# A change to a kernel

A Trainium2 kernel in raw Bass. Each change is traced through the code before it is run; then its result is given, and at the end why.

## The inputs

From the reference program:

~~~python
D_MODEL = 1024
BATCH = 1
SEQ = 256
DEPTH = 1
DEC_BATCH = 8
DEC_SEQ = 1
PAST_LEN = 2048
PAGE_SIZE = 128
D_CONV = D_MODEL
CONV_W = 3
N_RET_HEADS = 4
RET_DK = D_MODEL // N_RET_HEADS
RET_DV = 2 * RET_DK
RET_QK = N_RET_HEADS * RET_DK
RET_VDIM = N_RET_HEADS * RET_DV
RET_CHUNK = 128
ROPE_BASE = 10000.0
N_EXPERTS = 32
TOP_K = 4
D_FF = D_MODEL
SWIGLU_ALPHA = 1.702
SWIGLU_LIMIT = 7.0
EXPERT_BLOCK = 128
NORM_EPS = 1e-5
SPLIT_WIDTHS = (D_CONV, D_CONV, D_CONV, RET_QK, RET_QK, RET_VDIM, RET_VDIM, D_MODEL, D_MODEL)
N_IN_COLS = sum(SPLIT_WIDTHS)
kernel_name = "hybrid_conv_retention_moe_step"
_drawn_inputs = setup_inputs
def setup_inputs(seed: int = 0) -> dict:
    key = jax.random.key(seed)
    ks = jax.random.split(key, 20)
    f32 = jnp.float32
    nrm = lambda k, s, sc: jax.random.normal(k, s, f32) * sc
    return {
        "x_prompt": nrm(ks[0], (BATCH, SEQ, D_MODEL), 1.0),
        "x_sample": nrm(ks[1], (DEC_BATCH, DEC_SEQ, D_MODEL), 1.0),
        "state_conv": nrm(ks[2], (DEPTH, DEC_BATCH, CONV_W - 1, D_CONV), 0.5),
        "state_ret": nrm(ks[3], (DEPTH, DEC_BATCH, N_RET_HEADS, RET_DK, RET_DV), 0.1),
        "norm1": 1.0 + nrm(ks[4], (DEPTH, D_MODEL), 0.02),
        "w_in": nrm(ks[5], (DEPTH, D_MODEL, N_IN_COLS), D_MODEL ** -0.5),
        "conv_w": nrm(ks[6], (DEPTH, CONV_W, D_CONV), CONV_W ** -0.5),
        "w_a": nrm(ks[7], (DEPTH, D_CONV, D_MODEL), D_CONV ** -0.5),
        "w_b": nrm(ks[8], (DEPTH, RET_VDIM, D_MODEL), RET_VDIM ** -0.5),
        "w_o": nrm(ks[9], (DEPTH, D_MODEL, D_MODEL), D_MODEL ** -0.5),
        "norm2": 1.0 + nrm(ks[10], (DEPTH, D_MODEL), 0.02),
        "w_router": nrm(ks[11], (DEPTH, D_MODEL, N_EXPERTS), D_MODEL ** -0.5),
        "b_router": nrm(ks[12], (DEPTH, N_EXPERTS), 0.01),
        "w_e1": nrm(ks[13], (DEPTH, N_EXPERTS, D_MODEL, 2 * D_FF), D_MODEL ** -0.5),
        "b_e1": nrm(ks[14], (DEPTH, N_EXPERTS, 2 * D_FF), 0.02),
        "w_e2": nrm(ks[15], (DEPTH, N_EXPERTS, D_FF, D_MODEL), D_FF ** -0.5),
        "b_e2": nrm(ks[16], (DEPTH, N_EXPERTS, D_MODEL), 0.02),
        "norm_f": 1.0 + nrm(ks[17], (D_MODEL,), 0.02),
    }
def setup_inputs(seed=0):
    import zlib
    import numpy as np
    out = dict(_drawn_inputs(seed))
    spreads = {}
    factors = {'b_router': 2.813, 'b_e1': 5.501, 'b_e2': 6.277, 'norm_f': 2.87}
    for name, (base, spread) in spreads.items():
        noise = np.random.default_rng([zlib.crc32(name.encode()), seed]).standard_normal(out[name].shape)
        drawn = base * np.exp(spread * noise) if base else spread * noise
        out[name] = __import__('jax').numpy.asarray(drawn.astype(out[name].dtype))
    for name, factor in factors.items():
        out[name] = (out[name] * factor).astype(out[name].dtype)
    return out
~~~

## The kernel

This version passes the check below. Parts that the changes do not touch are left out, as marked.

~~~python
import concourse.bass as bass
from concourse import mybir
from contextlib import ExitStack
import numpy as np
F32 = mybir.dt.float32
BF16 = mybir.dt.bfloat16
I32 = mybir.dt.int32
ALU = mybir.AluOpType
ACT = mybir.ActivationFunctionType
AX = mybir.AxisListType
D = 1024
LP = 256
NS = 8
T = LP + NS
TT = 3
ROWS = (128, 128, NS)
KD = D // 128
H = 4
DK = D // H
DV = 2 * DK
NV = DV // 128
PAST = 2048
E = 32
TOP = 4
SLOTS = 64
PAIRS = E // 2
MAX_ROUNDS = -(-T // SLOTS)
ALPHA = 1.702
LIMIT = 7.0
EPS = 1e-5
PRIMED = 1
ADDS = 5
ADD_BANKS = (3, 6, 7, 4, 2)
TURN_BANKS = (5, 3)
Y_BANKS = (4, 2)
ADD_TILES = ((0, 0), (0, 1), (1, 0), (1, 1))
TILE_ORDER = (2, 0, 1)
EARLY = 128 + NS
TURNED_AT = (0, EARLY, 128)
SPLITS = ((0, 2, 0, D), (0, 0, 0, D), (1, 2, 0, D), (1, 0, 0, D),
          (0, 1, 0, D // 2), (0, 1, D // 2, D), (1, 1, 0, D // 2), (1, 1, D // 2, D))
RANKED = 4096.0
NO_LOGIT = 3.0e38
RING = 12
CH = 2048
MIXER_CHUNKS = 5 * RING
W1_CHUNKS = 4
W2_CHUNKS = W1_CHUNKS // 2
W1_KS, W2_FS = KD // W1_CHUNKS, KD // W2_CHUNKS
PAIR_CHUNKS = 2 * (W1_CHUNKS + W2_CHUNKS)
WIDE = W1_KS * 2 * D
SLOT_CHUNKS = WIDE // CH
RING_SLOTS = RING // SLOT_CHUNKS
WIDE_SLOTS = RING_SLOTS + 2
FIRST_ORDER = (0, 1, 2, 3, 6, 4, 5, 7, 8, 9, 10, 11)
SECOND_ORDER = (0, 1, 2, 3, 4, 5, 6, 7, 10, 11, 8, 9)
FIRST_HALVES = (5, 7)
COUNTED = PAIR_CHUNKS - 4
QUARTERS = 4
QUARTER_BANKS = (2, 0, 1, 2)
EPS_SUM, LAST_SUM, REST_SUM = 3, 4, 5
SQUARES = 6
SPARE_PAIRS = 2
SPARE_PARTS = 5
RAW_PARTS = 4
SUMS_BEHIND = 5
RAW_KS = KD // RAW_PARTS
WARMING = 10
WHOLE_CHUNKS = PAIR_CHUNKS - 2
SCRATCH = 2048
ARENA = 21672
OPENED = 7 * 512
C_ID = 0
C_KDEC = C_ID + 128
C_SLOT = C_KDEC + 2 * H
C_THR = C_SLOT + SLOTS
C_PICK = C_THR + MAX_ROUNDS
C_COS = C_PICK + E + 2
C_SIN, C_COSK, C_SINK = C_COS + T, C_COS + 2 * T, C_COS + 3 * T
C_MASK = C_COS + 4 * T
N_CONST = C_MASK + H * LP
TABLE_PARTS = (0, C_COS, C_MASK, N_CONST)
W_CB, W_CC, W_CH, W_Q, W_K, W_V, W_G, W_GA, W_GB = (0, 1024, 2048, 3072, 4096, 5120, 7168, 9216, 10240)
R_STATE, R_CONV, R_NORM, R_NORM2, N_PAR = 0, 2 * NS, 2 * NS + 3, 2 * NS + 4, 2 * NS + 5
def gamma(h):
    return 1.0 - 2.0 ** (-5 - h)
def shape_constants():
# ... lines 88 to 90 left out
    inv = f(10000.0) ** (-np.linspace(0.0, 1.0, 128, dtype=f))
    ang = (pos[None, :] * inv[:, None]).astype(f)
    c[:, C_COS:C_COS + T] = np.cos(ang)
    c[:, C_SIN:C_SIN + T] = np.sin(ang)
# ... lines 95 to 98 left out
    for h in range(H):
        d = q[None, :] - p[:, None]
        c[:, C_MASK + h * LP:C_MASK + (h + 1) * LP] = np.where(d >= 0, gamma(h) ** np.maximum(d, 0), 0.0)
        for t in range(2):
# ... lines 103 to 109 left out
def rows_before():
    p = np.arange(128)
    return (p[:, None] < p[None, :]).astype(np.float32)
def mixer_parts():
    def columns(name, row, c, last):
        return [(name, row + 512 * half, c, last) for half in range(2)]
    for g in range(2):
        yield from columns("w_in", 0, W_Q + 512 * g, ("proj", ("q", g), 3))
# ... lines 118 to 130 left out
    for g in range(2):
        for half in range(2):
            yield from columns("w_b", D * half, 512 * g, ("proj", ("wb", g), 3))
    for g in range(2):
        yield from columns("w_o", 0, 512 * g, ("wo", 1, g))
def ring_position(pair, n):
    if pair < SPARE_PAIRS:
        return None if n >= WHOLE_CHUNKS else WHOLE_CHUNKS * pair + n
    return PAIR_CHUNKS * pair - 2 * SPARE_PAIRS + n
def is_wide(pair):
    return SPARE_PAIRS <= pair < PAIRS - 2
def slot_of(pair, n):
    return ring_position(pair, n) % WIDE_SLOTS
def round_of_fillings():
    count, nth = [0] * WIDE_SLOTS, {}
    for pair in range(PAIRS):
        for n in range(PAIR_CHUNKS):
            if ring_position(pair, n) is not None and (n % 2 == 0 or not is_wide(pair)):
                at = slot_of(pair, n)
                count[at] += 1
                nth[pair, n] = count[at]
    return nth, count
FILLING, ROUND_FILLINGS = round_of_fillings()
LOOP_FILLINGS = 2 * PAIR_CHUNKS // WIDE_SLOTS
assert all(FILLING[pair + 2, n] == FILLING[pair, n] + LOOP_FILLINGS
           for pair in range(SPARE_PAIRS, PAIRS - 3) for n in range(0, PAIR_CHUNKS, 2))
def laid_out_mixer(inputs):
    parts = [inputs[name][0, row:row + 512, c:c + 512].reshape(4, 128, 512).transpose(1, 0, 2)
             for name, row, c, _ in mixer_parts()]
    return np.ascontiguousarray(np.stack(parts)).reshape(MIXER_CHUNKS, 128, CH)
def laid_out_experts(inputs):
    w1 = np.asarray(inputs["w_e1"][0]).reshape(PAIRS, W1_CHUNKS, 2 * W1_KS, 128, 2 * D).transpose(0, 1, 3, 2, 4)
    w2 = np.asarray(inputs["w_e2"][0]).reshape(PAIRS, W2_CHUNKS, 2 * W2_FS, 128, D).transpose(0, 1, 3, 2, 4)
    out = np.empty((PAIRS, PAIR_CHUNKS // 2, 128, 2 * WIDE), np.float32)
    out[:, :W1_CHUNKS].reshape(w1.shape)[...] = w1
    out[:, W1_CHUNKS:].reshape(w2.shape)[...] = w2
    by_columns = w2[-1, -1].reshape(128, KD, 2, QUARTERS, 128).transpose(0, 3, 1, 2, 4)
    out[-1, -1].reshape(by_columns.shape)[...] = by_columns
    return out
def along_partitions(rows):
    return np.ascontiguousarray(rows.T.reshape(KD, 128, len(rows)).transpose(1, 0, 2))
def laid_out_rows(inputs):
    return along_partitions(np.concatenate((inputs["state_conv"][0].reshape(2 * NS, D), inputs["conv_w"][0],
                                            inputs["norm1"], inputs["norm2"])))
def laid_out_tail(inputs):
    p = np.arange(128)
    same_row = (p[:, None] % 32 == p[None, :] % 32).astype(np.float32)
    return np.concatenate([same_row, np.repeat(inputs["norm_f"].reshape(4, 256), 32, axis=0)], axis=1)
PROJ_BANKS = 3
RS_BANK, TURN_BANK, SUM_BANK = 3, 4, 5
FIRST_BANKS = (3, 4, 6, 7)
DEFERRED = (3,)
LATE = (0, 1, 2)
INSIDE = 2
LATE_WORDS = 2 * (INSIDE * DV + len(LATE) * DK)
LATE_PAIR = 3
LATE_BASE = 16
STEP_EVERY = 5.0
SUMMED = 4
VALUES_TO_STEP = 14.0
CONV_ORDER = (("cc", 0), ("ch", 0), ("cc", 1), ("cb", 0), ("ch", 1))
def mixer_order():
    main = []
    def proj(name, work=3.6):
        main.extend([(("proj", name, j), work) for j in range(4)])
# ... lines 196 to 248 left out
    at = {e: i for i, e in enumerate(order)}
# ... lines 250 to 255 left out
    count, plan = [0] * 8, {}
    def use(name, bank):
        count[bank] += 1
        plan[name] = (bank, count[bank])
# ... lines 260 to 296 left out
def build(nc, a, o):
# ... lines 298 to 300 left out
    with ctx:
        def sb(name, shape, dt=F32):
            return ctx.enter_context(nc.sbuf_tensor(name, shape, dt))
        def sem(name):
            return ctx.enter_context(nc.semaphore(name))
        ring = sb("ring", [128, RING, CH])
# ... lines 307 to 321 left out
        def view(at, *dims):
            n = int(np.prod(dims))
            assert at + n <= ARENA
            v = arena[:, at:at + n]
            if len(dims) == 2:
                v = v.rearrange("p (a b) -> p a b", a=dims[0])
            if len(dims) == 3:
                v = v.rearrange("p (a b c) -> p a b c", a=dims[0], b=dims[1])
            return v
# ... lines 331 to 353 left out
        S = [view(17480 + 1024 * n, 2, DV) for n in range(3)]
        vb = [view(20552 + 512 * n, DV) for n in range(2)]
        cc = view(8704, 4, T)
        U = view(9760, 4, T + 2)
# ... lines 358 to 380 left out
        P = view(2048, TT * 2 * SLOTS // 2).bitcast(BF16).rearrange("p (t s) -> p t s", s=SLOTS)
# ... lines 382 to 411 left out
        psum = [ctx.enter_context(nc.psum_tensor(f"bank{n}", [128, 512], F32)) for n in range(8)]
# ... lines 413 to 416 left out
        def mask(h, n):
            return cst[:, C_MASK + h * LP:C_MASK + h * LP + n]
        v_kept_dram = nc.dram_tensor("v_kept", (H, 128, 2, DV), F32, kind="Internal").ap()
        k_kept_dram = nc.dram_tensor("k_kept", (H, 128, 2, DK), F32, kind="Internal").ap()
        late_dram = nc.dram_tensor("late", (128, LATE_WORDS), F32, kind="Internal").ap()
        def v_dram_of(h):
            return late_dram[:, 2 * DV * h:2 * DV * (h + 1)].rearrange("p (t v) -> p t v", t=2) if h < INSIDE else v_kept_dram[h]
        def k_dram_of(h):
            at = 2 * INSIDE * DV + 2 * DK * h
            return late_dram[:, at:at + 2 * DK].rearrange("p (t k) -> p t k", t=2) if h in LATE else k_kept_dram[h]
        v_dram = nc.dram_tensor("v_decode", (H, NS, DV), F32, kind="Internal").ap()
        chunk = [sem(f"chunk{n}") for n in range(RING)]
        slot_in = [chunk[SLOT_CHUNKS * n] for n in range(RING_SLOTS)] + [sem("rT_slot_in"), sem("merged_slot_in")]
# ... lines 430 to 461 left out
        late_in, late_done, late_read, late_out = raw_in
# ... lines 463 to 472 left out
        half_used = sem("half_used")
# ... lines 474 to 487 left out
        def fill(pe, name):
            bank, n = plan[name]
            if n > 1:
                pe.wait_ge(emptied[bank], n - 1)
            return psum[bank]
        def fills(ins, name):
            ins.then_inc(filled[plan[name][0]], 1)
        def read(eng, name):
            bank, n = plan[name]
            eng.wait_ge(filled[bank], n)
            return psum[bank]
        def empties(ins, name):
            ins.then_inc(emptied[plan[name][0]], 1)
        def was_read(eng, name):
            bank, n = plan[name]
            eng.wait_ge(emptied[bank], n)
        def was_filled(eng, name):
            bank, n = plan[name]
            eng.wait_ge(filled[bank], n)
# ... lines 507 to 510 left out
        def quarter_is_done(eng, r, it, q):
            if q % 2 == 0:
                eng.wait_ge(quarter_done, 2 * r + q // 2 + 1)
            elif q == 1:
                eng.wait_ge(chunk_used, COUNTED * it + COUNTED)
            else:
                eng.wait_ge(down_done, 2 * it + 2)
        def bank_of_quarter(t, q):
            return psum[((6, 7), (4, 5))[t][q % 2]][:, 0:256]
        def bank_of_logits(t):
            return "last_logits" if t == 1 else "logits"
        w_mixer, w_pairs = a["w_mixer"], a["w_pairs"]
        @block.sync
        def _(sp):
            def load_tables(n):
                c = slice(TABLE_PARTS[n], TABLE_PARTS[n + 1])
                sp.dma_start(cst[:, c], a["tables"][:, c]).then_inc(cst_in[n], 16)
            mixer = [last for *_, last in mixer_parts()]
            assert len(mixer) == MIXER_CHUNKS
            def slot_free(n):
                was_filled(sp, mixer[n])
            def load_first(k):
                n, c = k // 4, slice(512 * (k % 4), 512 * (k % 4 + 1))
                sp.dma_start(ring[:, n, c], w_mixer[n][:, c]).then_inc(first_w[k], 16)
            sp.dma_start(par[:, :, :], a["rows"]).then_inc(par_in, 16)
# ... lines 536 to 559 left out
                    else:
                        sp.wait_ge(chunk_used, COUNTED * it + (2 * (W1_CHUNKS - 1) + (W2_CHUNKS - 1) * e + part + 1))
            def load_spare(pair, parts):
                src = w_pairs[pair, PAIR_CHUNKS // 2 - 1][:, WIDE:2 * WIDE]
                for part in parts:
                    if part < len(spare):
                        dst, c = spare[part], slice(D * part, D * (part + 1))
                    else:
                        at = D * len(spare) + 512 * (part - len(spare))
                        dst, c = (spare_low, spare_high)[part - len(spare)], slice(at, at + 512)
                    sp.dma_start(dst, src[:, c]).then_inc(spare_in, 16)
            def load_opened(pair):
                src = w_pairs[pair, WHOLE_CHUNKS // 2][:, 0:WIDE]
                sp.dma_start(opened[:, :], src[:, 0:OPENED]).then_inc(opened_in, 16)
                sp.dma_start(short[:, :], src[:, OPENED:WIDE]).then_inc(opened_in, 16)
            def load_pair(it, pair, number, fresh=False, r=None):
                def is_free(n):
                    position = ring_position(number, n)
                    if n >= WIDE_SLOTS:
                        used(it, n - WIDE_SLOTS)
                    elif number == 0:
                        if not fresh:
                            return
                        if n < RING_SLOTS:
                            for part in range(SLOT_CHUNKS):
                                slot_free(MIXER_CHUNKS - RING + SLOT_CHUNKS * n + part)
                        elif n == RING_SLOTS:
                            was_filled(sp, ("proj", ("wb", 1), 3))
                        else:
                            was_filled(sp, ("wo", 1, 1))
                            was_filled(sp, "logits")
                            was_filled(sp, "last_logits")
                    else:
                        before = position - WIDE_SLOTS - ring_position(number - 1, 0)
                        used(it - 1, before)
                for n in FIRST_ORDER if number == 0 else SECOND_ORDER if number == 1 else range(PAIR_CHUNKS):
                    src = w_pairs[bass.ds(pair, 1), n // 2].rearrange("o p n -> p (o n)")
                    mine = src[:, WIDE * (n % 2):WIDE * (n % 2 + 1)]
                    if ring_position(number, n) is None:
                        if number > 0:
                            used(it - 1, n)
                        if number > 0 or not fresh:
                            if n == WHOLE_CHUNKS:
                                if number == 0:
                                    sp.wait_ge(late_out, 16 * len(LATE) * r + LATE_BASE)
                                load_opened(number)
                            else:
                                load_spare(number, range(SPARE_PARTS))
                        continue
                    at = slot_of(number, n)
                    dst = slots[at]
                    if number == PAIRS - 1 and n >= PAIR_CHUNKS - 2 * W2_CHUNKS:
                        is_free(n)
                        mine_in = piece[n - (PAIR_CHUNKS - 2 * W2_CHUNKS)]
                        for f in range(W2_FS):
                            sp.dma_start(dst[:, D * f:D * (f + 1)], mine[:, D * f:D * (f + 1)])\
                                .then_inc(mine_in[f] if f < W2_FS - 1 else slot_in[at], 16)
                    elif not is_wide(number):
                        if number == 0 and fresh and n == WIDE_SLOTS:
                            sp.wait_ge(xn2_ready, 4)
                            load_spare(0, (2,))
                        if number == 0 and fresh and n in FIRST_HALVES:
                            for half in range(2):
                                if n == RING_SLOTS - 1 and half == 0:
                                    sp.wait_ge(half_used, 1)
                                elif n == RING_SLOTS - 1 or half == 0:
                                    was_filled(sp, ("wo", 1, 1))
                                else:
                                    is_free(n)
                                cols = slice(WIDE // 2 * half, WIDE // 2 * (half + 1))
                                sp.dma_start(dst[:, cols], mine[:, cols]).then_inc(slot_in[at], 16)
                            continue
                        is_free(n)
                        sp.dma_start(dst, mine).then_inc(slot_in[at], 16)
                        if number == 0 and fresh and n == 4:
                            was_filled(sp, ("hT", 2, 0))
                            sp.wait_ge(xn2_ready, 1)
                            sp.wait_ge(hs_ready, 4)
                            load_spare(0, (0,))
                    elif n % 2 == 0:
                        is_free(n + 1)
                        sp.dma_start(wide_slots[at // 2], src).then_inc(slot_in[at], 16)
            def load_tail(r):
                sp.wait_ge(late_done, 2 * len(LATE) * (r + 1) + LATE_BASE)
                sp.dma_start(tail, a["tail"]).then_inc(tail_in, 16)
                sp.dma_start(nfb, a["norm_f"].rearrange("(o n) -> o n", o=1).to_broadcast([128, D])).then_inc(tail_in, 16)
            def load_late(r):
                used(r * PAIRS + SPARE_PAIRS - 1, WHOLE_CHUNKS)
                sp.dma_start(opened[:, 0:LATE_WORDS], late_dram).then_inc(late_in, 16)
                used(r * PAIRS + SPARE_PAIRS - 1, PAIR_CHUNKS - 1)
                sp.dma_start(late_v[INSIDE], v_kept_dram[LATE[INSIDE]]).then_inc(late_in, 16)
            def store_late(r):
                sp.wait_ge(late_read, 2 * len(LATE) * (r + 1) + LATE_BASE)
                for i, h in enumerate(LATE):
                    sp.dma_start(o["ret_prompt"][0, 0, h].rearrange("(k p) v -> p k v", p=128), late_st[i]).then_inc(late_out, 16)
            def load_rest(r):
                for pair in range(1, 4):
                    load_pair(r * PAIRS + pair, pair, pair)
                    if pair == LATE_PAIR - 1:
                        load_late(r)
                with sp.Fori(2, PAIRS // 2 - 1) as two:
                    load_pair(r * PAIRS + two * 2, two * 2, 4)
                    load_pair(r * PAIRS + two * 2 + 1, two * 2 + 1, 5)
                load_tail(r)
                for pair in range(PAIRS - 2, PAIRS):
                    load_pair(r * PAIRS + pair, pair, pair)
                store_late(r)
            was_filled(sp, ("rsT", H - 1))
            sp.wait_ge(router_ready, 1)
            load_opened(0)
            sp.wait_ge(prepared, 1)
            load_spare(0, (1, 3, 4))
            load_pair(0, 0, 0, fresh=True)
            load_rest(0)
            sp.wait_ge(rounds_ready, 1)
            rounds = sp.value_load(rounds_i[0:1, 0:1], min_val=1, max_val=MAX_ROUNDS)
            with sp.If(rounds > 1):
                with sp.Fori(1, rounds) as r:
                    sp.wait_ge(down_done, 2 * PAIRS * r)
                    load_pair(r * PAIRS, 0, 0, r=r)
                    load_rest(r)
            sp.wait_ge(kept_read, 2 * len(DEFERRED))
            sp.dma_start(o["ret_prompt"][0, 0, DEFERRED[0]].rearrange("(k p) v -> p k v", p=128), st_kept[0]).then_inc(kept_out, 16)
            for t in range(2):
                sp.wait_ge(y_scaled, t + 1)
                if t == 0:
                    sp.wait_ge(y_last, 1)
                    sp.dma_start(o["y_prompt"][0, 0:128, :], hx[:, 0, :]).then_inc(y_out, 16)
                else:
                    sp.dma_start(y_by_quarter[:, :, 2:4, :], by_quarter[:, 1, :, 2:4, :]).then_inc(y_out, 16)
            sp.wait_ge(hs_out, 1)
            sp.wait_ge(late_out, 16 * len(LATE) * rounds + LATE_BASE)
            for j in range(2):
                sp.dma_start(o["y_sample"][:, 0, 256 * j:256 * (j + 1)], hs[32 * j:32 * j + NS, :]).then_inc(y_out, 16)
            sp.wait_ge(y_out, 16 * 7)
            sp.wait_ge(kept_out, 16 * len(DEFERRED))
        @block.gpsimd
        def _(pool):
# ... lines 698 to 708 left out
            def load(n):
                h, b = divmod(n, NS)
                if n >= 3:
                    pool.wait_ge(S_out[n % 3], 16 * (n // 3))
                    pool.wait_ge(S_read, n - 2)
                pool.dma_start(S[n % 3], src[b, h].rearrange("(k p) v -> p k v", p=128)).then_inc(S_in[n % 3], 16)
            def load_v(n):
                h, b = divmod(n, NS)
                if b == 0:
                    pool.wait_ge(vs_out[h % 2], 64 * (h // 2 + 1))
                if n >= 2:
                    pool.wait_ge(S_new, n - 1)
                pool.dma_start(vb[n % 2], v_dram[h, b:b + 1, :].to_broadcast([128, DV])).then_inc(vb_in[n % 2], 16)
# ... lines 722 to 738 left out
            for n in range(3):
                pool.wait_ge(S_out[n], 16 * len(range(n, total, 3)))
            pool.dma_start(hx[0:NS, 2, :], a["x_sample"][:, 0, :]).then_inc(x_in[2], 16)
            was_filled(pool, ("rs", H - 1))
# ... lines 743 to 760 left out
            def rest(i):
                part, t, lo, hi = SPLITS[i]
                n = ROWS[t]
                pool.wait_ge(part_ready, i + 1)
                is_part = xp[:, t, part, lo:hi] if t < 2 else sample_part[0:n, part, :]
                if part == 0:
                    src, dst = xn2[t][0:n, lo:hi], xn2[t][0:n, lo:hi]
                else:
                    src, dst = xn2[t][0:n, lo:hi], xp[:, t, 2, lo:hi] if t < 2 else sample_part[0:n, 2, :]
                    pool.wait_ge(rest_ready, SPLITS.index((0, t, lo, hi)) + 1)
                pool.tensor_tensor(dst, src, is_part, ALU.subtract).then_inc(rest_ready, 1)
            for i in range(4):
                rest(i)
# ... lines 774 to 801 left out
        def _(ac):
# ... lines 803 to 913 left out
            def norm2(t):
                n = ROWS[t]
                ac.activation(squares2[t][0:n, :], hx[0:n, t, :], ACT.Square, accum_out=stat[0:n, t:t + 1]).then_inc(sumsq2, 1)
                ac.wait_ge(mean2, TILE_ORDER.index(t) + 1)
                ac.activation(stat[:, 6 + t:7 + t], stat[:, 3 + t:4 + t], ACT.Sqrt).then_inc(root2, 1)
            def split(part, t, lo=0, hi=D):
                n = ROWS[t]
                if part == 0:
                    ac.wait_ge(xn2_ready, TILE_ORDER.index(t) + 1 + (1 if lo else 0))
                else:
                    ac.wait_ge(rest_ready, SPLITS.index((0, t, lo, hi)) + 1)
                dst = xp[:, t, part, lo:hi] if t < 2 else sample_part[0:n, part, :]
                ac.activation(dst, xn2[t][0:n, lo:hi], ACT.Copy).then_inc(part_ready, 1)
            use = ("wo", 2, 0)
            bank = read(ac, use)
# ... lines 929 to 956 left out
            def low_half(g):
                ac.wait_ge(gathered, 2 * g + (1 + PRIMED))
                ac.activation(xgT[:, 0:4, :], psum[6][:, :].rearrange("p (k s) -> p k s", k=4), ACT.Copy).then_inc(xg_lo, 1)
            def state_half(i, g):
                ac.activation(st_kept[i][:, g, :], read(ac, ("st", DEFERRED[i], g))[:, :], ACT.Copy).then_inc(kept_read, 1)
# ... lines 962 to 966 left out
            split(1, 1, D // 2, D)
            ac.wait_ge(rest_ready, len(SPLITS))
            state_half(0, 0)
            state_half(0, 1)
            ac.wait_ge(rounds_ready, 1)
            rounds = ac.value_load(rounds_i[0:1, 0:1], min_val=1, max_val=MAX_ROUNDS)
            def square(t, q):
                dst = unused_squares[2 * q + t] if q < 2 else squares3[:, 2 * (q - 2) + t, :]
                at = LAST_SUM if q == QUARTERS - 1 else q
                ac.activation(dst.rearrange("p (c n) -> p c n", c=2), by_quarter[:, t, :, q, :],
                              ACT.Square, scale=D ** -0.5, accum_out=sums3[:, t, at:at + 1]).then_inc(quarter_squared, 1)
            with ac.Fori(0, rounds) as r:
                def late_state(i):
                    for g in range(2):
                        ac.wait_ge(late_done, 2 * len(LATE) * r + (2 * i + g + 1 + LATE_BASE))
                        ac.activation(late_st[i][:, g, :], psum[g][:, :], ACT.Copy).then_inc(late_read, 1)
                def expert_pair(pair, last=False, late=False):
                    it = r * PAIRS + pair
                    ac.wait_ge(pg_turned, it + (1 + PRIMED))
# ... lines 986 to 1046 left out
        def _(v):
# ... lines 1048 to 1051 left out
            def own(ins):
                steps[0] += 1
                ins.then_inc(dve, 1)
            def settle():
                v.wait_ge(dve, steps[0])
            def prepare_experts():
# ... lines 1058 to 1074 left out
                v.sem_inc(prepared, 1)
            def mean_to(src, dst, out_sem):
                v.tensor_scalar(dst, src, 1.0 / D, EPS, ALU.mult, ALU.add).then_inc(out_sem, 1)
            v.wait_ge(const_set, 7)
            own(v.memset(stat[:, 15:16], EPS))
            own(v.memset(sums3[:, :, EPS_SUM:EPS_SUM + 1], EPS))
            v.wait_ge(par_in, 16)
            for k in range(KD):
                if k % RAW_KS == 0:
                    v.wait_ge(raw_in[k // RAW_KS], 16)
                v.tensor_scalar(x_gained[:, k, :], x_raw[:, k, :], par[:, k, R_NORM:R_NORM + 1], None, ALU.mult).then_inc(xg_ready, 1)
            v.wait_ge(x_squared, 2)
            own(v.tensor_tensor(x_squares[:, 0:2, :], x_squares[:, 0:2, :], x_squares[:, 2:4, :], ALU.add))
# ... lines 1088 to 1100 left out
            def normalize():
                v.wait_ge(xg_ready, KD)
                v.tensor_tensor(xnT[:, :, :], x_gained[:, :, :], rinv.rearrange("p (o t) -> p o t", o=1).to_broadcast([128, KD, T]),
                                ALU.mult).then_inc(xn_ready, 1)
                v.wait_ge(xn_ready, 1)
                v.tensor_copy(xsT[:, :, 0:NS], xnT[:, :, LP:T]).then_inc(xsT_ready, 1)
            def rotate(event):
# ... lines 1108 to 1113 left out
                def times(i, x, table):
                    if (name, g) == ("k", 0):
                        return v.scalar_tensor_tensor(rot[:, i, :], x, DK ** -0.5, table, ALU.mult, ALU.mult)
                    return v.tensor_tensor(rot[:, i, :], x, table, ALU.mult)
# ... lines 1118 to 1123 left out
                was_read(v, hi)
                v.tensor_tensor(dst[:, j - 1, :], rot[:, 0, :], rot[:, 1, :], ALU.subtract).then_inc(qk_ready, 1)
                v.tensor_tensor(dst[:, j, :], rot[:, 2, :], rot[:, 3, :], ALU.add).then_inc(qk_ready, 1)
                qk[0] += 2
                v.wait_ge(qk_ready, qk[0])
# ... lines 1129 to 1194 left out
                    def tap(j, i):
                        return par[:, 4 * g + j, R_CONV + i:R_CONV + i + 1]
# ... lines 1197 to 1256 left out
            def turned(t, g):
                n = ROWS[t]
                use = ("hT", t, g)
                k = 4 if t < 2 else KD
                empties(v.tensor_copy(hT[:, 4 * g:4 * g + k, TURNED_AT[t]:TURNED_AT[t] + n],
                                      read(v, use)[:, 0:k * n].rearrange("p (k q) -> p k q", k=k)), use)
# ... lines 1263 to 1266 left out
            def wide(x):
                return x.to_broadcast([128, TT, E])
            def logits(t):
                n = ROWS[t]
                return v.scalar_tensor_tensor(L[0:n, t, :], psum[plan[bank_of_logits(t)][0]][0:n, E * t:E * (t + 1)],
                                              stat[0:n, 9 + t:10 + t], router_b[0:n, :], ALU.mult, ALU.add)
            def choose(tiles, some):
                own(v.memset(top8[:, some, TOP:8], NO_LOGIT))
                settle()
                for t in tiles:
                    own(v.match_replace(gt[:, t, :], top8[:, t, :], L[:, t, :], NO_LOGIT))
                settle()
                v.tensor_tensor(sel_b[:, some, :], gt[:, some, :], L[:, some, :], ALU.not_equal).then_inc(selected, 1)
            def first_pair(n, t):
                return rg[:, n, t, 0:2].rearrange("p (e o) -> p e o", o=1).to_broadcast([128, 2, SLOTS])
            def hot(dst, t):
                return v.tensor_tensor(dst, slot_no.rearrange("p (o s) -> p o s", o=1).to_broadcast([128, 2, SLOTS]),
                                       first_pair(0, t), ALU.is_equal)
            def scaled(t, lo, hi):
                n = ROWS[t]
                v.scalar_tensor_tensor(xn2[t][0:n, lo:hi], hx[0:n, t, lo:hi], stat[0:n, 9 + t:10 + t], n2b[0:n, lo:hi],
                                       ALU.mult, ALU.mult).then_inc(xn2_ready, 1)
# ... lines 1289 to 1362 left out
            def high_half(g):
                v.wait_ge(gathered, 2 * g + (2 + PRIMED))
                v.tensor_copy(xgT[:, 4:8, :], psum[7][:, :].rearrange("p (k s) -> p k s", k=4)).then_inc(xg_hi, 1)
# ... lines 1366 to 1389 left out
            def per_slot(n):
                return rgc[:, n, :, :].rearrange("p t (e o) -> p (t e) o", o=1).to_broadcast([128, 2 * TT, SLOTS])
            def one_hots(g, it):
                v.wait_ge(cols_ready, g)
                v.wait_ge(gathered, 2 * g + PRIMED)
                v.tensor_tensor(P, slots, per_slot(0), ALU.is_equal).then_inc(P_ready, 1)
                v.wait_ge(P_ready, 2 * g + (1 + PRIMED))
                v.wait_ge(pg_turned, it + PRIMED)
                v.tensor_tensor(Pg, P, per_slot(1), ALU.mult).then_inc(P_ready, 1)
            def add_results(n):
                v.wait_ge(combined, ADDS * n + 1)
                v.tensor_tensor(hs[:, :], hs[:, :], psum[ADD_BANKS[0]][:, 0:256], ALU.add).then_inc(added, 1)
                for i, (t, c) in enumerate(ADD_TILES):
                    v.wait_ge(combined, ADDS * n + (i + 2))
                    v.tensor_tensor(hx[:, t, 512 * c:512 * (c + 1)], hx[:, t, 512 * c:512 * (c + 1)],
                                    psum[ADD_BANKS[i + 1]][:, :], ALU.add).then_inc(added, 1)
                v.wait_ge(added, ADDS * n + 2 * ADDS)
            def activate(it, e):
                v.wait_ge(up_done, 2 * it + (e + 1))
                v.tensor_scalar(gcl, psum[2 * e][:, :], LIMIT, None, ALU.min).then_inc(g_clip, 1)
                if e == 1:
                    v.wait_ge(act_turned, 2 * it + 1)
                v.tensor_scalar(ucl, psum[2 * e + 1][:, :], LIMIT, -LIMIT, ALU.min, ALU.max).then_inc(u_clip, 1)
                v.wait_ge(g_clip, 2 * it + e + 1)
                v.wait_ge(u_clip, 2 * it + e + 1)
                v.scalar_tensor_tensor(ucl, ucl, 1.0, gcl, ALU.add, ALU.mult).then_inc(ug_ready, 1)
                v.wait_ge(ug_ready, 2 * it + e + 1)
                v.wait_ge(sig_ready, 2 * it + e + 1)
                v.tensor_tensor(acts, ucl, sig, ALU.mult).then_inc(act_ready, 1)
            def expert_pair(r, pair, first=False, last=False):
                it = r * PAIRS + pair
                if not first:
                    add_results(it - 1)
                activate(it, 0)
                one_hots(it + 1, it + 1)
                activate(it, 1)
                high_half(it + 1)
                for e in range(1 if last else 2):
                    v.wait_ge(down_done, 2 * it + e + 1)
                    v.tensor_copy(ysb[SLOTS * e:SLOTS * (e + 1), 0:512], psum[Y_BANKS[e]][0:64, :]).then_inc(y_ready, 1)
            def add_quarter(r, it, q):
                for t in range(2):
                    if q < 2:
                        v.wait_ge(quarter_combined, 4 * r + 2 * q + t + 1)
                    else:
                        v.wait_ge(combined, ADDS * it + (1 if q == 2 else 4) + t)
                    v.tensor_tensor(by_quarter[:, t, :, q, :], by_quarter[:, t, :, q, :],
                                    bank_of_quarter(t, q).rearrange("p (c n) -> p c n", c=2),
                                    ALU.add).then_inc(quarter_added if q < 2 else added, 1)
# ... lines 1439 to 1470 left out
        def _(pe):
# ... lines 1472 to 1474 left out
            def chunk_ready(n):
                pe.wait_ge(chunk[n % RING], 16 * (n // RING + 1))
            def weight(n, k):
                return ring[:, n % RING, 512 * k:512 * (k + 1)]
            first = {}
            def chunks_of(name, groups=1):
                if name not in first:
                    first[name] = at[0]
                    at[0] += 2 * groups
                return first[name]
            def project(event):
                _, name, j = event
                rhs, groups = {"wa": (aT, 1), "wb": (rT, 2)}.get(name[0], (x_gained if name == ("k", 0) else xnT, 1))
                n = chunks_of(name, groups)
                bank = fill(pe, event)
                for k in range(KD * groups):
                    if j == 0 and k % 4 == 0:
                        chunk_ready(n + k // 4)
                    ins = pe.matmul(bank[:, 0:T], weight(n + k // 4, k % 4)[:, 128 * j:128 * (j + 1)], rhs[:, k, :],
                                    start=k == 0, stop=k == KD * groups - 1)
                fills(ins, event)
# ... lines 1496 to 1616 left out
            def out_product(t, c, ks=range(KD)):
                bank = fill(pe, ("wo", t, c)) if ks[0] == 0 else psum[plan["wo", t, c][0]]
                for k in ks:
                    ins = pe.matmul(bank[:, :], merged[:, k, 128 * t:128 * (t + 1)], weight(n + 2 * c + k // 4, k % 4),
                                    start=k == 0, stop=k == KD - 1)
                if ks[-1] == KD - 1:
                    fills(ins, ("wo", t, c))
                return ins
            def turn(t, g):
                rows = ROWS[t]
                if t == 2:
                    pe.wait_ge(h_decode, 1)
                else:
                    was_read(pe, ("wo", t, g))
                bank = fill(pe, ("hT", t, g))
                for i in range(4 if t < 2 else KD):
                    k = 4 * g + i
                    ins = pe.transpose(bank[:, rows * i:rows * (i + 1)], hx[0:rows, t, 128 * k:128 * (k + 1)],
                                       ident[0:rows, 0:rows])
                fills(ins, ("hT", t, g))
            def route_logits(t, ks=range(KD)):
                if t == 1 and ks[0] == 0:
                    fill(pe, "last_logits")
                rows = ROWS[t]
                for g in range(2 if t < 2 else 1):
                    if 4 * g in ks:
                        was_read(pe, ("hT", t, g))
                for k in ks:
                    ins = pe.matmul(psum[plan[bank_of_logits(t)][0]][0:rows, E * t:E * (t + 1)], hT[:, k, TURNED_AT[t]:TURNED_AT[t] + rows],
                                    router[:, k, :], start=k == 0, stop=k == KD - 1)
                return ins
            def early_logits():
                for t, g in ((2, 0), (0, 0), (0, 1)):
                    was_read(pe, ("hT", t, g))
                bank = fill(pe, "early_logits")
                for k in range(KD):
                    j = k % 4
                    ins = pe.matmul(bank[32 * j:32 * (j + 1), 0:EARLY], router[:, k, :], hT[:, k, 0:EARLY], start=k < 4, stop=k >= 4)
                fills(ins, "early_logits")
            def logits_of_rows():
                was_read(pe, "early_logits")
                bank = fill(pe, "logits")
                for t in (0, 2):
                    ins = pe.matmul(bank[0:ROWS[t], E * t:E * (t + 1)], early[:, TURNED_AT[t]:TURNED_AT[t] + ROWS[t]],
                                    cst[:, C_PICK:C_PICK + E], start=True, stop=True)
                fills(ins, "logits")
            def final_states(first, last):
                pe.wait_ge(kept_in, 32 * len(DEFERRED))
                for step in range(first, last):
                    i, g, t = step // 4, step // 2 % 2, step % 2
                    use = ("st", DEFERRED[i], g)
                    bank = fill(pe, use) if t == 0 else psum[plan[use][0]]
                    ins = pe.matmul(bank[:, :], k_kept[i][:, t, 128 * g:128 * (g + 1)], v_kept[i][:, t, :],
                                    start=t == 0, stop=t == 1)
                    if t == 1:
                        fills(ins, use)
# ... lines 1673 to 1682 left out
            for t, g in ((2, 0), (0, 0), (0, 1), (1, 0)):
                turn(t, g)
            out_product(1, 1, range(0, 4)).then_inc(half_used, 1)
            pe.wait_ge(router_ready, 1)
            early_logits()
# ... lines 1688 to 1691 left out
            def rank(bank, t, tiles):
                for i in tiles:
                    ins = pe.matmul(bank[0:ROWS[t], E * t:E * (t + 1)], (tri_b if i == t else ones_b)[0:ROWS[i], 0:ROWS[t]],
                                    sel_b[0:ROWS[i], i, :], start=i == tiles[0], stop=i == tiles[-1])
                return ins
            def first_gather(half, tile):
                for k in range(4 * half, 4 * half + 4):
                    out, c = psum[6 + half][:, 128 * (k % 4):128 * (k % 4 + 1)], slice(128 * k, 128 * (k + 1))
                    if tile == 0:
                        for part in range(3):
                            pe.matmul(out, xp[:, 0, part, c], P[:, 0:2, :], start=part == 0 and k == 4 * half, stop=False)
                    elif tile == 1:
                        pe.matmul(out, xn2[1][:, c], P32, start=False, stop=False)
                    else:
                        ins = pe.matmul(out, xps[:, c], P[:, 4:6, :], start=False, stop=k % 4 == 3)
                if tile == 2:
                    ins.then_inc(gathered, 1)
# ... lines 1709 to 1753 left out
            def combine(n):
                pe.wait_ge(y_ready, 2 * n + 2)
                pe.wait_ge(y_hi_ready, 2 * n + 2)
                for j in range(4):
                    ins = pe.matmul(psum[ADD_BANKS[0]][32 * j:32 * (j + 1), 0:256], pgT[:, LP:LP + 32],
                                    ysb[:, 256 * j:256 * (j + 1)], start=True, stop=True)
                ins.then_inc(combined, 1)
                for i, (t, c) in enumerate(ADD_TILES):
                    pe.matmul(psum[ADD_BANKS[i + 1]][:, :], pgT[:, 128 * t:128 * (t + 1)], ysb[:, 512 * c:512 * (c + 1)],
                              start=True, stop=True).then_inc(combined, 1)
            def late_state(r, i):
                if i == 0:
                    pe.wait_ge(late_in, 32 * (r + 1) + LATE_BASE)
                else:
                    pe.wait_ge(late_read, 2 * len(LATE) * r + 2 * i + LATE_BASE)
                for g in range(2):
                    for t in range(2):
                        ins = pe.matmul(psum[g][:, :], late_k[i][:, t, 128 * g:128 * (g + 1)], late_v[i][:, t, :], start=t == 0, stop=t == 1)
                    ins.then_inc(late_done, 1)
            def expert_pair(r, pair, number, loops=0, late=False):
                it = r * PAIRS + pair
                g = it
                first, last = number == 0, number == PAIRS - 1
                def slot_ready(n):
                    if ring_position(number, n) is None:
                        if n == WHOLE_CHUNKS:
                            pe.wait_ge(opened_in, 32 * (SPARE_PAIRS * r + number + 1))
                        else:
                            pe.wait_ge(spare_in, 16 * SPARE_PARTS * (SPARE_PAIRS * r + number + 1))
                    elif (number, n) in FILLING:
                        at = slot_of(number, n)
                        pe.wait_ge(slot_in[at], 16 * (ROUND_FILLINGS[at] * r + loops * LOOP_FILLINGS + FILLING[number, n])
                                   + 16 * slot_base[at])
                def held(n, at):
                    if ring_position(number, n) is None:
                        if n == WHOLE_CHUNKS:
                            return opened[:, at:at + 512] if at < OPENED else short[:, :]
                        if at < D * len(spare):
                            return spare[at // D][:, at % D:at % D + 512]
                        return spare_high if at % D else spare_low
                    return slots[slot_of(number, n)][:, at:at + 512]
                def first_layer(e, ks):
                    for k in ks:
                        if e == 0 and k in (0, 4):
                            pe.wait_ge(xg_hi if k else xg_lo, g + (1 + PRIMED))
                        n = W1_CHUNKS * e + k // W1_KS
                        if k >= 0 and k % W1_KS == 0:
                            slot_ready(n)
                        for q in range(2):
                            for side in range(2):
                                out = psum[2 * e + q][64 * side:64 * (side + 1), :]
                                c = D * q + 512 * side
                                if k < 0:
                                    pe.matmul(out, pick[:, e, :], bp[:, c:c + 512], start=True, stop=False)
                                else:
                                    ins = pe.matmul(out, xgT[:, k, 64 * e:64 * (e + 1)],
                                                    held(n, 2 * D * (k % W1_KS) + c), start=False, stop=k == KD - 1)
                        if k >= 0 and k % W1_KS == W1_KS - 1:
                            ins.then_inc(up_done if k == KD - 1 else chunk_used, 1)
                pe.wait_ge(pick_ready, g + 1)
                if first:
                    first_layer(0, range(-1, KD))
                    pe.wait_ge(added, ADDS * it + ADDS)
                    final_states(2, 4)
                else:
                    before = W1_KS if last else 6
                    first_layer(0, range(-1, before))
                    pe.wait_ge(xg_hi, g + (1 + PRIMED))
                    combine(it - 1)
                    first_layer(0, range(before, KD))
                pe.wait_ge(P_ready, 2 * g + (2 + PRIMED))
                for t, n in enumerate(ROWS):
                    ins = pe.transpose(psum[TURN_BANKS[0]][:, 128 * t:128 * t + n],
                                       Pg[0:n, 2 * t:2 * t + 2, :].rearrange("p e s -> p (e s)"), ident[0:n, 0:n])
                ins.then_inc(pg_turned, 1)
                if first:
                    pe.wait_ge(kept_read, 2 * len(DEFERRED))
                    pe.wait_ge(rest_ready, len(SPLITS))
                pe.wait_ge(added, ADDS * it + ADDS)
                def turn_acts(e):
                    pe.wait_ge(act_ready, 2 * it + e + 1)
                    for k in range(4):
                        ins = pe.transpose(psum[TURN_BANKS[e]][:, 128 * k:128 * (k + 1)], acts[:, 128 * k:128 * (k + 1)], ident)
                    ins.then_inc(act_turned, 1)
                def second_layer(e, fs):
                    if fs[0] == 0:
                        for side in range(2):
                            ins = pe.matmul(psum[Y_BANKS[e]][64 * side:64 * (side + 1), :], pick[:, e, :],
                                            bp2[:, 512 * side:512 * (side + 1)], start=True, stop=False)
                        if e == 1:
                            ins.then_inc(pick_read, 1)
                        pe.wait_ge(actT_ready, 2 * it + (e + 1))
                    for f in fs:
# ... lines 1847 to 1855 left out
                        for side in range(2):
                            ins = pe.matmul(psum[Y_BANKS[e]][64 * side:64 * (side + 1), :], lhs,
                                            held(n, D * (f % W2_FS) + 512 * side), start=False, stop=f == KD - 1)
                        if f % W2_FS == W2_FS - 1:
                            ins.then_inc(down_done if f == KD - 1 else chunk_used, 1)
                def last_columns():
                    for q in range(QUARTERS):
                        n = PAIR_CHUNKS - W2_CHUNKS + q // 2
                        for side in range(2):
                            ins = pe.matmul(psum[QUARTER_BANKS[q]][64 * side:64 * (side + 1), 128 * q:128 * (q + 1)], pick[:, 1, :],
                                            bp2[:, 512 * side + 128 * q:512 * side + 128 * (q + 1)], start=True, stop=False)
                        if q == 0:
                            pe.wait_ge(actT_ready, 2 * it + 2)
# ... lines 1869 to 1925 left out
                else:
                    second_layer(1, range(0, 4))
                    if late:
                        pe.wait_ge(late_read, 2 * len(LATE) * (r + 1) + LATE_BASE)
                    second_layer(1, range(4, KD))
            with pe.Fori(0, rounds) as r:
# ... lines 1932 to 1941 left out
            pe.wait_ge(tail_in, 32 * rounds)
            pe.matmul(psum[3][:, 0:1], same_row, stat[:, 4:5], start=True, stop=True).then_inc(hs_summed, 1)
INPUTS = ["x_prompt", "x_sample", "state_conv", "state_ret", "norm2",
          "w_router", "b_router", "b_e1", "b_e2", "norm_f"]
OUTPUTS = [("y_prompt", (1, LP, D)), ("y_sample", (NS, 1, D)), ("conv_prompt", (1, 1, 2, D)),
           ("ret_prompt", (1, 1, H, DK, DV)), ("conv_sample", (1, NS, 2, D)), ("ret_sample", (1, NS, H, DK, DV))]
def kernel(**inputs):
# ... lines 1949 to 1959 left out
    a = {n: nc.dram_tensor(f"in_{n}", x.shape, F32, kind="ExternalInput").ap() for n, x in arrays.items()}
    o = {n: nc.dram_tensor(f"out_{n}", s, F32, kind="ExternalOutput").ap() for n, s in OUTPUTS}
# ... lines 1962 to 1965 left out
~~~

## The check

Each version is built for the chip and then run in the instruction-level simulator with its race detector on. The run must end, and the outputs must be finite and agree with the reference within bounds. A version can fail by a data race, a semaphore race, a deadlock, NaN or inf, wrong values, a read of memory that it has not written, or a refusal by the build. The simulator fills memory that was never written with NaN and refuses most reads of bytes that still belong to an earlier tile.

## Change 1, to the kernel above

~~~diff
--- before.py
+++ after.py
@@ -55,6 +55,7 @@
 FIRST_ORDER = (0, 1, 2, 3, 6, 4, 5, 7, 8, 9, 10, 11)
 SECOND_ORDER = (0, 1, 2, 3, 4, 5, 6, 7, 10, 11, 8, 9)
 FIRST_HALVES = (5, 7)
+BY_HALVES = (1, 0)
 COUNTED = PAIR_CHUNKS - 4
 QUARTERS = 4
 QUARTER_BANKS = (2, 0, 1, 2)
@@ -147,7 +148,7 @@
         for n in range(PAIR_CHUNKS):
             if ring_position(pair, n) is not None and (n % 2 == 0 or not is_wide(pair)):
                 at = slot_of(pair, n)
-                count[at] += 1
+                count[at] += 2 if (pair, n) == BY_HALVES else 1
                 nth[pair, n] = count[at]
     return nth, count
 FILLING, ROUND_FILLINGS = round_of_fillings()
@@ -572,7 +573,7 @@
                 src = w_pairs[pair, WHOLE_CHUNKS // 2][:, 0:WIDE]
                 sp.dma_start(opened[:, :], src[:, 0:OPENED]).then_inc(opened_in, 16)
                 sp.dma_start(short[:, :], src[:, OPENED:WIDE]).then_inc(opened_in, 16)
-            def load_pair(it, pair, number, fresh=False, r=None):
+            def load_pair(it, pair, number, fresh=False, r=None, round_no=None):
                 def is_free(n):
                     position = ring_position(number, n)
                     if n >= WIDE_SLOTS:
@@ -618,6 +619,15 @@
                         if number == 0 and fresh and n == WIDE_SLOTS:
                             sp.wait_ge(xn2_ready, 4)
                             load_spare(0, (2,))
+                        if (number, n) == BY_HALVES:
+                            for half in range(2):
+                                if half == 0:
+                                    sp.wait_ge(half_used, round_no + 2)
+                                else:
+                                    is_free(n)
+                                cols = slice(WIDE // 2 * half, WIDE // 2 * (half + 1))
+                                sp.dma_start(dst[:, cols], mine[:, cols]).then_inc(slot_in[at], 16)
+                            continue
                         if number == 0 and fresh and n in FIRST_HALVES:
                             for half in range(2):
                                 if n == RING_SLOTS - 1 and half == 0:
@@ -654,7 +664,7 @@
                     sp.dma_start(o["ret_prompt"][0, 0, h].rearrange("(k p) v -> p k v", p=128), late_st[i]).then_inc(late_out, 16)
             def load_rest(r):
                 for pair in range(1, 4):
-                    load_pair(r * PAIRS + pair, pair, pair)
+                    load_pair(r * PAIRS + pair, pair, pair, round_no=r)
                     if pair == LATE_PAIR - 1:
                         load_late(r)
                 with sp.Fori(2, PAIRS // 2 - 1) as two:
@@ -1808,6 +1818,8 @@
                                 else:
                                     ins = pe.matmul(out, xgT[:, k, 64 * e:64 * (e + 1)],
                                                     held(n, 2 * D * (k % W1_KS) + c), start=False, stop=k == KD - 1)
+                        if first and e == 0 and k == 0:
+                            ins.then_inc(half_used, 1)
                         if k >= 0 and k % W1_KS == W1_KS - 1:
                             ins.then_inc(up_done if k == KD - 1 else chunk_used, 1)
                 pe.wait_ge(pick_ready, g + 1)
~~~

### Trace

1. The hunks, in order.
 - `BY_HALVES = (1, 0)` is a new constant naming pair 1, chunk 0.
 - `round_of_fillings` counts two fillings for that chunk, so `FILLING` and `ROUND_FILLINGS` of its slot rise.
 - `load_pair` gains the parameter `round_no`.
 - A new branch in `load_pair` splits that load into two DMAs of `WIDE // 2` columns. The first waits on `half_used` at `round_no + 2`, the second on `is_free(n)`, and both increment `slot_in[at]`.
 - `load_rest` passes `round_no=r`.
 - `first_layer` adds `ins.then_inc(half_used, 1)` when `first and e == 0 and k == 0`.

2. Slot numbers. `W1_KS = 8 // 4 = 2`, `WIDE = 2*2*1024 = 4096`, `RING_SLOTS = 6`, `WIDE_SLOTS = 8`, `PAIR_CHUNKS = 12`, `WHOLE_CHUNKS = 10`. `ring_position(1, 0) = 10*1 + 0 = 10`, so `slot_of(1, 0) = 2`. The earlier occupant is position 2, which is pair 0, chunk 2. `is_free(0)` for number 1 computes `before = 10 - 8 - 0 = 2`, which names the same chunk: `used(it - 1, 2)`.

3. Filling counts. For slot 2, pair 0 chunk 2 is filling 1. Pair 1 chunk 0 adds 2, so its `nth` is 3. The tensor queue's `slot_ready(0)` of pair 1 waits for `16*3` plus the base, which needs the earlier load and both halves. Later entries of slot 2 all shift by one, and the round total shifts too, so `ROUND_FILLINGS[at] * r` stays in step. The assertion compares pairs from 2 up with pairs two later, so a uniform shift leaves it true. The counting is consistent.

4. Value of `half_used`. `out_product(1, 1, range(0, 4)).then_inc(half_used, 1)` gives 1 before the rounds. Each round adds one in pair 0, because `first` is `number == 0`. In round 0 the value becomes 2 and the wait is `0 + 2`. In round 1 it becomes 3 and the wait is `1 + 2`. The older wait `sp.wait_ge(half_used, 1)` comes from the first increment, and the tensor queue makes both in program order. No deadlock appears, since pair 0's chunk 0 does not depend on pair 1's load.

5. Can one matmul carry two increments here? At k = 0, `k % W1_KS == W1_KS - 1` reads `0 == 1`, which is false, so only the new increment is attached. `ins` was assigned in that trip, since k is not negative. This closes.

6. Which bytes does half 0 overwrite? `cols = slice(0, 2048)` of `slots[2]`. The reader of those bytes in pair 0 is `held(n, 2 * D * (k % W1_KS) + c)` with `n = W1_CHUNKS * e + k // W1_KS`. For e = 0:
 - k = 0 and 1 read chunk 0 (slot 0);
 - k = 2 and 3 read chunk 1 (slot 1);
 - k = 4 reads chunk 2 with offset `2048*0 + c`, c in {0, 512, 1024, 1536}, each 512 wide, hence columns 0 to 2047 of slot 2;
 - k = 5 reads columns 2048 to 4095.
 The last reader of half 0 is therefore k = 4. The new signal is raised at k = 0, after the reads of the first half of slot 0, which is another slot.

7. Does another wait on the sync queue before that DMA cover k = 4? Pair 0 loads in `FIRST_ORDER`, ending 8, 9, 10, 11. Chunks 8 and 9 are at or above `WIDE_SLOTS`, so `is_free` calls `used(0, 0)` and `used(0, 1)`. `used` is partly left out; its names point to the `chunk_used` increments after k = 1 and k = 3. Chunks 10 and 11 have position None, and with `number == 0` and `fresh` the branch simply continues. `load_rest(0)` then starts with pair 1, and `SECOND_ORDER` begins with n = 0. So the strongest printed order before half 0 is that k = 3 has finished. Nothing there reaches k = 4.

8. Can k = 4 be held off or forced ahead? In pair 0, `first_layer(0, range(-1, KD))` waits at k = 4 on `xg_hi`, then on `slot_ready(2)`. Both come after the k = 0 increment in the tensor queue's program order, and neither signals the sync queue. The sync queue can pass `half_used >= 2` and issue the DMA while the k = 4 matmuls are still waiting or streaming. The Trainium skill's overview page states that the engines run in parallel and synchronise only through semaphores; here no semaphore runs from the k = 4 read to the DMA write. The DMA's fixed cost may delay the bytes, but that is not an order.

9. Is the overwrite also unordered with the earlier filling? Pair 0's chunk 2 load writes all of `slots[2]` and increments `slot_in[2]`. Its completion is first observed by the tensor queue at k = 4, after the k = 0 signal. The sync queue has not waited on `slot_in[2]` either. The Trainium skill's DMA page says that two DMAs through the same engine are not ordered in their writes, so issue order does not settle this. Two writes of columns 0 to 2047 are thus also unordered.

10. The same gap touches the semaphore. The wait for pair 0, chunk 2 is at 16 plus the base, and half 0's increments to the same `slot_in[2]` may begin before it passes. The DMA page warns that two DMAs in flight on one semaphore can meet a wait with mixed increments. This is a second fault of the same cause, but it arises when the second DMA completes, later than its unordered write.

11. Half 1 waits through `is_free(0)`, which names chunk 2, whose last reader is k = 5. Columns 2048 to 4095 are read only by k = 5, so this half is ordered as before.

12. Later rounds. The sync queue waits `down_done` for all earlier pairs before pair 0. Pair 1's half 0 again waits only for that round's k = 0, so the gap repeats. Operand shapes are legal: `dst[:, cols]` and `mine[:, cols]` are both 128 by 2048.

13. Weighing. Certain on every schedule is the missing order between the k = 4 matmuls reading `slots[2][:, 0:2048]` and the DMA of pair 1 chunk 0's first half writing them. The write-write pair on the slot and the shared increments on `slot_in[2]` follow from it. Wrong values are possible only if the run continues past the detector. The forecast is a data race, first met at that half-slot write in round 0, with a semaphore race as the nearest alternative.

Verdict before the run: it fails with a data race (chance of passing: 4 in 100).

### Result

The version failed with a data race.

~~~text
RaceCondition: Single-core race (core 0)
WRITE(ring) without proper synchronization with prior op READ(ring) which is PE instruction #1357, but this WRITE is only synchronized with PE instructions through #1356. The current op is SDMA packets on HWDGE queue of SP (qSPDynamicHW) engines 0,1,2,3,4,5,6,7,8,9,10,11,12,13,14,15 (#94 on engine 0).
Prior Instruction I-4921 :  PE Matmult wait:S[chunk4]>=R[PE_tmp_4918] out=[dt.float32@bank0_set:[[512, 64], [1, 512]]] in=[dt.float32@ring_set+8192:[[24576, 128], [1, 512]], dt.float32@arena_set+512:[[21672, 128], [1, 64]]] start_tensor_calc=False stop_tensor_calc=False tile_size=(128, 64) tile_position=(0, 0) 
Current Instruction I-221 :  SP DMACopy wait:S[half_used]>=2 out=[dt.float32@ring_set+8192:[[24576, 128], [1, 2048]]] in=[dt.float32@in_w_pairs_set+6291456:[[8192, 128], [1, 2048]]] queue=qSPDynamicHW mode=Copy oob_is_err=True cce_op=AluOpType.bypass single_packet=False ant_dge_precooked=True  update:S[chunk4]+=16
~~~

## Trying a fix

Step 6 found this fault. `ring_set+8192` is `slots[2][:, 0:2048]`; PE #1357, writing `bank0` after a wait on `chunk4`, is a k = 4 matmul. I-221, waiting for `half_used` at 2, is half 0 of pair 1, chunk 0. The increment belongs at k = 4.

~~~diff
--- before.py
+++ after.py
@@ -1819,5 +1819,5 @@
                                     ins = pe.matmul(out, xgT[:, k, 64 * e:64 * (e + 1)],
                                                     held(n, 2 * D * (k % W1_KS) + c), start=False, stop=k == KD - 1)
-                        if first and e == 0 and k == 0:
+                        if first and e == 0 and k == 4:
                             ins.then_inc(half_used, 1)
                         if k >= 0 and k % W1_KS == W1_KS - 1:
~~~

The last k = 4 matmul follows every read of half 0 and the wait on `slot_in[2]`, so the new write and its increments are ordered after both. 4 % 2 is 0, so it carries no second increment. `half_used` still rises once a round, and k = 4 needs nothing from pair 1, so no deadlock is expected. The remaining risk is a count of `slot_in[2]` in a left-out line. Chance of passing: 91 in 100.

The patched version passed the check.

The pass confirms the order of half 0 behind the k = 4 reads, and no count of `slot_in[2]` in a left-out line failed the check; the patched version was not run on a chip. The patch cures the fault with no more order than needed. It gives up only the overlap of half 0 with the k = 4 matmuls, since by step 7 the sync queue has already waited for k = 3, and it keeps the split. Half 0 still need not wait for k = 5. No other printed place needs the repair.

## Why change 1 failed

The deciding rule, from the message and the overview page, is that a DMA write needs a semaphore that follows the last reader of the bytes it overwrites, where that reader is another engine than the one that issues the DMA. A signal from an earlier read of another slot does not supply it.

Before the change the whole load waited in `is_free(0)` for pair 0's chunk 2, which likely meant the `chunk_used` increment after k = 5.

A chip could be harmed too: that page calls unsynced access to the same memory a real hazard. Corrupted weights there: not run.

The trace in hindsight. The forecast was right. Step 6 decided it, by setting the place of the last read of half 0 against the place of the signal.

Step 7 rested on the partly left-out `used`; the message, which orders the write through #1356 and no further, bears it out.

The second faults of steps 9 and 10, the unordered fillings and the shared `slot_in[2]`, were not reported by the run. The patched version closes both: the tensor queue passes `slot_ready(2)` before the k = 4 matmuls, and `half_used` rises only after them. The new write therefore follows the earlier filling, and its increments are ordered after the wait that does not count them.

To carry over. When a ring load is split so that its first half starts on an early signal, compute the slot it overwrites and check that the signal, together with the waits already made on that queue, puts the write after the last read of that half of that same slot, and after its earlier filling was waited for.
